# A change to a kernel

A Trainium2 kernel in raw Bass. Each change is traced through the code before it is run; then its result is given, and at the end why.

## The inputs

From the reference program:

~~~python
D_MODEL = 1024
BATCH = 1
SEQ = 256
DEPTH = 2
N_MIXERS = 2
N_RWKV_LAYERS = (DEPTH + 1) // 2
N_GMLP_LAYERS = DEPTH // 2
N_MEM = 256
RWKV_HEAD = 64
RWKV_HEADS = D_MODEL // RWKV_HEAD
LORA_DECAY = 64
LORA_AAA = 64
LORA_GATE = 160
GN_EPS = 64e-5
GMLP_CHUNK = 128
GMLP_WIDTH = 2 * D_MODEL
GMLP_GROUP_DIM = 128
GMLP_GROUPS = GMLP_WIDTH // GMLP_GROUP_DIM
XATTN_HEADS = 4
XATTN_HEAD_DIM = D_MODEL // XATTN_HEADS
D_FF = 2816
RMS_EPS = 1e-6
N_A_LAYERS = DEPTH // 2
N_B_LAYERS = DEPTH - N_A_LAYERS
A_HEADS = 8
A_KEY_DIM = 128
A_VAL_DIM = D_MODEL // A_HEADS
A_FORGET_DIM = A_HEADS * A_KEY_DIM
A_VAL_WIDTH = A_HEADS * A_VAL_DIM
A_IN_WIDTH = 2 * A_FORGET_DIM + 2 * A_VAL_WIDTH
A_CHUNK = 64
B_WINDOWS = (128, 512, 2048)
B_DILATIONS = (1, 4, 16)
B_GROUPS = 3
B_HEADS = 16
B_HEAD_DIM = D_MODEL // B_HEADS
B_QKV_WIDTH = B_GROUPS * B_HEADS * B_HEAD_DIM
B_BLOCK = 128
NUM_BUCKETS = 32
MAX_DISTANCE = 2048
EPS = 1e-6
_drawn_inputs = setup_inputs
def setup_inputs(seed=0):
    out = dict(first_inputs(seed))
    for name, value in second_inputs(seed + 1).items():
        if name != "x":
            out[name + "_2"] = value
    return out
def setup_inputs(seed=0):
    import zlib
    import numpy as np
    out = dict(_drawn_inputs(seed))
    spreads = {}
    factors = {'mem_norm': 4.624,
     'xattn_norm': 7.285,
     'rwkv_w1': 3.633,
     'rwkv_w2': 3.595,
     'rwkv_k_k': 2.846,
     'rwkv_ln_b': 6.795,
     'gmlp_v_norm': 5.664,
     'k_gain_2': 4.108,
     'b_q_gain_2': 3.857}
    for name, (base, spread) in spreads.items():
        noise = np.random.default_rng([zlib.crc32(name.encode()), seed]).standard_normal(out[name].shape)
        drawn = base * np.exp(spread * noise) if base else spread * noise
        out[name] = __import__('jax').numpy.asarray(drawn.astype(out[name].dtype))
    for name, factor in factors.items():
        out[name] = (out[name] * factor).astype(out[name].dtype)
    return out
~~~

## The kernel

This version passes the check below. Parts that the changes do not touch are left out, as marked.

~~~python
from contextlib import ExitStack
import math
import numpy as np
import concourse.bass as bass
from concourse import mybir
F32 = mybir.dt.float32
F32R = mybir.dt.float32r
I32 = mybir.dt.int32
ALU = mybir.AluOpType
ACT = mybir.ActivationFunctionType
AX = mybir.AxisListType
P = 128
T = 256
D = 1024
NC = D // P
F = 2816
FC = F // P
RING = 4
# ... lines 19 to 25 left out
    def done(self, ins, label):
        ins.then_inc(self.sem, 1)
        self.n += 1
        self.counts[label] = self.n
    def wait(self, eng, label):
        eng.wait_ge(self.sem, self.counts.get(label, 1))
# ... lines 32 to 38 left out
    at, out = 0, {}
# ... lines 40 to 54 left out
HEAD = 64
GROUPS = 3
# ... lines 57 to 95 left out
    st = []
# ... lines 97 to 122 left out
    base, row = 0, {8: 0, WIDE: 0}
    for s in out:
        s.base, s.row = base, row[s.width]
# ... lines 126 to 162 left out
        self.hi = sb("hi", [P, RING, WIDE * P], F32R)
        self.lo = sb("lo", [P, RING, WIDE * P], F32R)
# ... lines 165 to 173 left out
        self.base = -(-nc.sbuf_base // 64) * 64
# ... lines 175 to 195 left out
        self.bank = [ctx.enter_context(nc.psum_tensor(f"bank{b}", [P, 512], F32)) for b in range(8)]
# ... lines 197 to 200 left out
        self.slab_used = sem("slab_used")
        self.banks_freed = sem("banks_freed")
        self.h_hi, self.h_lo = sem("h_hi_ready"), sem("h_lo_ready")
        self.kv_hi, self.kv_lo = sem("kv_hi_ready"), sem("kv_lo_ready")
# ... lines 205 to 224 left out
        self.act_done = Steps(sem("mixer_activations"), counts.setdefault("mixer_activations", {}))
# ... lines 226 to 228 left out
    def at(self, name, offset, shape, dt=F32):
# ... lines 230 to 239 left out
class Shared:
# ... lines 241 to 294 left out
    def pe_slab(self, pe, s, bank, moving, ready=None, chunks=range(NC), first=True, whole=True, spare=3, parted=False):
        k, q = self.k, s % RING
        pe.wait_ge(k.lo_ready, s + 1)
        pe.wait_ge(k.banks_freed, RING + s + 1 - spare)
        out = bank[:, :T]
        for kc in chunks:
            if ready:
                ready(kc)
            xh, xl = moving(kc)
            wh, wl = (w[:, q, kc * P:(kc + 1) * P] for w in (k.hi, k.lo))
            last = kc == NC - 1
            pe.matmul(out, wh, xh, start=first and kc == 0, stop=False)
            if parted and kc == 3:
                self.pe_parted(pe, out, wh, xl)
            else:
                pe.matmul(out, wh, xl, start=False, stop=False)
            mm = pe.matmul(out, wl, xh, start=False, stop=last)
        if whole:
            mm.then_inc(k.slab_used, 1)
    def pe_keep_awake(self, pe, n, weights, moving=None):
# ... lines 315 to 325 left out
    def act_stage(self, act, st, follow=None, between=None, split_first=False):
# ... lines 327 to 335 left out
    def pe_stage(self, pe, st, moving, ready, between=None, after_first=None, rest=False, chunks_first=False, pair=False, entry=False):
        k = self.k
        def first_pair(middle):
            for chunks in (range(st.width - 1), range(st.width - 1, st.width)):
                if chunks.start and middle:
                    middle()
                for q in range(2):
# ... lines 343 to 346 left out
                    for kc in chunks:
                        ready(0, kc)
                        xh, xl = moving(0, kc)
                        wh, wl = (w[:, q, kc * P:(kc + 1) * P] for w in (k.hi, k.lo))
# ... lines 351 to 353 left out
                    if last:
                        mm.then_inc(k.slab_used, 1)
        def body(i, skip=0, parted=False):
            for q in range(skip, RING):
                s, kg = st.base + RING * i + q, q % st.per_tile
                pe.wait_ge(k.lo_ready, s + 1)
                if kg == 0:
                    pe.wait_ge(k.banks_freed, s + 1)
                out = k.bank[q - kg][:, :T]
                for kc in range(st.width):
                    if q < st.per_tile:
                        ready(kg, kc)
                    xh, xl = moving(kg, kc)
                    wh, wl = (w[:, q, kc * P:(kc + 1) * P] for w in (k.hi, k.lo))
# ... lines 368 to 374 left out
                mm.then_inc(k.slab_used, 1)
        def by_chunks():
            for kc in range(st.width):
                ready(0, kc)
                for q in range(RING):
                    if kc == 0:
                        pe.wait_ge(k.lo_ready, st.base + q + 1)
                        pe.wait_ge(k.banks_freed, st.base + q + 1)
                    xh, xl = moving(0, kc)
                    wh, wl = (w[:, q, kc * P:(kc + 1) * P] for w in (k.hi, k.lo))
# ... lines 385 to 387 left out
                    if kc == st.width - 1:
                        mm.then_inc(k.slab_used, 1)
# ... lines 390 to 429 left out
    def pe_first_stage(self, pe, st, pair=False, norm=None):
# ... lines 431 to 435 left out
        self.pe_stage_h(pe, st, entry=True)
    def pe_stage_h(self, pe, st, after_first=None, rest=False, pair=False, entry=False):
        k, n = self.k, self.split_n["pe"] - NC
        self.pe_stage(pe, st, lambda kg, kc: (k.Hh[:, kc, :], k.Hl[:, kc, :]),
                      lambda kg, kc: pe.wait_ge(k.h_lo, n + kc + 1), after_first=after_first, rest=rest, pair=pair, entry=entry)
    def dve_project(self, dve, st, dest, scaled=True, before=None, between=None):
# ... lines 442 to 444 left out
        def body(i, ahead):
            for q in range(RING):
                s = st.base + RING * i + q
                dve.wait_ge(k.slab_used, s + 1)
# ... lines 449 to 454 left out
                ins.then_inc(k.banks_freed, 1)
                self.dve_lo(dve, s + RING, q, ahead)
        run(dve, st, body, between)
    def prep(self, eng, e, src, gain, c, split=True, square=True, wait=None):
        k, twice = self.k, gain == "final_norm"
        ns, nq = self.split_n[e] + c, self.square_n[e] + c
        scale = k.both_gains[:, c:c + 1] if twice else k.v1(gain, c)
        if e == "act":
            if wait:
                wait(c)
            if split:
                if twice:
                    eng.wait_ge(k.both_ready, 2)
                eng.activation(k.Hh[:, c, :], src[:, c, :], ACT.Copy, scale=scale).then_inc(k.h_hi, 1)
# ... lines 469 to 472 left out
            if twice:
                if c >= 2:
                    eng.wait_ge(k.fsq_added, c - 1)
                eng.activation(k.FSQ[:, c % 2, :], src[:, c, :], ACT.Square, scale=k.v1(gain, c)).then_inc(k.fsq_ready, 1)
        else:
            if split:
                eng.wait_ge(k.h_hi, ns + 1)
                eng.scalar_tensor_tensor(k.Hl[:, c, :], src[:, c, :], scale,
                                         k.Hh[:, c, :].bitcast(F32), ALU.mult, ALU.subtract).then_inc(k.h_lo, 1)
# ... lines 482 to 510 left out
    def act_resid(self, act, st, gain, keys=False):
        k, split = self.k, gain not in UNSPLIT
        for c in range(NC):
# ... lines 514 to 518 left out
            if gain:
                self.prep(act, "act", k.X, gain, c, split,
                          wait=lambda _: act.wait_ge(k.banks_freed, RING + s + st.per_tile))
# ... lines 522 to 530 left out
    def dve_resid(self, dve, st, coef, gain, keys=False):
        k, split = self.k, gain not in UNSPLIT
        late = st.per_tile == 1
        def prepare(c):
            dve.wait_ge(k.banks_freed, RING + st.base + (c + 1) * st.per_tile)
            self.prep(dve, "dve", k.X, gain, c, split)
        for c in range(NC):
            s = st.base + c * st.per_tile
            dve.wait_ge(k.slab_used, s + st.per_tile)
            dve.scalar_tensor_tensor(k.X[:, c, :], k.bank[s % RING][:, :T], coef, k.X[:, c, :],
                                     ALU.mult, ALU.add).then_inc(k.banks_freed, st.per_tile)
# ... lines 542 to 552 left out
    def norm(self, eng, e, then=None):
# ... lines 554 to 560 left out
        elif e == "act":
# ... lines 562 to 564 left out
            eng.activation(k.STD[:], k.bank[4][:, :T], ACT.Sqrt, bias=k.col(C_EPS), scale=1.0 / D).then_inc(k.std_ready, 1)
# ... lines 566 to 571 left out
    def norm_twice(self, eng, e, then=None):
# ... lines 573 to 579 left out
        elif e == "act":
            eng.wait_ge(k.ss_ready, n + 1)
            eng.wait_ge(k.rstd_ready, n)
            eng.activation(k.STD[:], k.bank[4][:, :T], ACT.Sqrt, bias=k.both_gains[:, NC:NC + 1], scale=1.0 / D).then_inc(k.std_ready, 1)
            eng.activation(k.FSTD[:], k.bank[4][:, T:], ACT.Sqrt, bias=k.col(C_EPS), scale=1.0 / D).then_inc(k.fstd_ready, 1)
# ... lines 585 to 598 left out
    def norm_exp(self, eng, e):
        k, n = self.k, self.norm_n[e]
        if e == "act":
            eng.wait_ge(k.ss_ready, n + 1)
            eng.activation(k.STD[:], k.bank[4][:, :T], ACT.Ln, bias=k.col(C_EPS), scale=1.0 / D).then_inc(k.std_ready, 1)
            eng.wait_ge(k.std_ready, n + 1)
            eng.activation(k.R[:], k.STD[:], ACT.Exp, scale=-0.5).then_inc(k.rstd_ready, 1)
        self.norm_n[e] += 1
class FeedForward:
    def __init__(self, sh, name, order, nxt, keys_next=False, keys_now=False, normed_twice=False):
        self.sh, self.k, self.n, self.next_gain = sh, sh.k, order, nxt
# ... lines 610 to 614 left out
        sh, k = self.sh, self.k
# ... lines 616 to 621 left out
        done = 2 + FC * self.n
# ... lines 623 to 625 left out
    def act(self, act):
        sh, k, st = self.sh, self.k, self.st_in
# ... lines 628 to 630 left out
        def body(i, ahead, split_before=False):
            for j in range(2):
# ... lines 633 to 642 left out
                act.activation(k.Ah[:, bass.ds(m, 1), :].rearrange("p a t -> p (a t)"), k.act32[:, j, :],
                               ACT.Copy).then_inc(k.ah_ready, 1)
# ... lines 645 to 650 left out
    def dve(self, dve):
        sh, k, st = self.sh, self.k, self.st_in
# ... lines 653 to 661 left out
        def body(i, ahead, split_before=False, entry_banks=False):
            for j in range(2):
# ... lines 664 to 666 left out
                dve.wait_ge(k.slab_used, s + 1)
# ... lines 668 to 671 left out
                dve.wait_ge(k.slab_used, s + 2)
                dve.wait_ge(k.a_ready, g + 1)
                dve.tensor_tensor(k.up[:, j, :], up_bank[:, :T], k.R[:], ALU.mult).then_inc(k.banks_freed, 2)
                dve.wait_ge(k.silu_done, g + 3)
                dve.wait_ge(k.banks_freed, RING + s + 2)
# ... lines 677 to 694 left out
class Memory:
    def __init__(self, sh):
        self.sh, self.k, self.st = sh, sh.k, sh.stage["mem_kv"]
        k = sh.k
        self.M = k.at("mem_x", 88 * KB, [P, NC, T])
        self.VT = k.at("mem_vt", k.A0 + 8 * KB, [P, NC, T])
    def pe_half(self, pe, i):
        sh, k, n = self.sh, self.k, self.sh.split_n["pe"]
        s, half = i // 2, i % 2
        sh.pe_slab(pe, self.st.base + s, k.bank[s], lambda kc: (k.Hh[:, kc, :], k.Hl[:, kc, :]),
                   (lambda kc: pe.wait_ge(k.h_lo, n + kc + 1)) if s == 0 else None, chunks=range(4 * half, 4 * half + 4),
                   first=half == 0, whole=half == 1, spare=RING)
    def pe_rest(self, pe):
        sh = self.sh
        sh.split_n["pe"] += NC
        sh.pe_stage_h(pe, self.st, rest=True)
    def pe_values(self, pe):
        k = self.k
        for b in range(4):
            pe.wait_ge(k.banks_freed, RING + self.st.base + NC + 2 * b + 2)
# ... lines 715 to 729 left out
        st = self.st
        self.sh.act_hi(act, st.base + s + RING, s % RING, st.width if s + RING < st.slabs else st.ahead, (st.base + s) // RING + 1)
    def dve_slab(self, dve, s):
        sh, k, st = self.sh, self.k, self.st
        at, q = st.base + s, s % RING
# ... lines 735 to 737 left out
        dve.wait_ge(k.slab_used, at + 1)
        dve.tensor_tensor(out, k.bank[q][:, :T], k.R[:], ALU.mult).then_inc(k.banks_freed, 1)
        sh.dve_lo(dve, at + RING, q, st.width if s + RING < st.slabs else st.ahead)
    def act_values(self, act):
        k = self.k
        for b in range(4):
            k.pe_done.wait(act, f"mem.vt{b}")
            src = k.bank[4 + b][:].rearrange("p (c h j) -> p c h j", c=2, h=2)
            dst = k.memv[:, :, 2 * b * P:(2 * b + 2) * P].rearrange("p h (c j) -> p c h j", c=2)
            k.act_done.done(act.activation(dst, src, ACT.Copy), f"mem.v{b}")
class CrossAttention:
    HEADS, DH = 4, 256
    def __init__(self, sh, name, nxt):
        self.sh, self.k, self.name, self.next_gain = sh, sh.k, name, nxt
# ... lines 752 to 759 left out
        self.st = k.at(n + "st", a + 32 * KB, [P, 4, 4, 2])
    def pe(self, pe):
        sh, k, n = self.sh, self.k, self.name
        sh.pe_first_stage(pe, self.sq)
        def scores(h):
            pe.wait_ge(k.banks_freed, RING + self.sq.base + 2 * h + 2)
# ... lines 766 to 805 left out
        sh, k, n = self.sh, self.k, self.name
# ... lines 807 to 830 left out
        sh, k, n = self.sh, self.k, self.name
# ... lines 832 to 858 left out
class GatedMlp:
    G = 16
    def __init__(self, sh, name, nxt):
        self.sh, self.k, self.next_gain = sh, sh.k, nxt
# ... lines 863 to 867 left out
        self.VT = k.at("gVT", a + 32 * KB, [P, 2 * self.G, P])
# ... lines 869 to 878 left out
    def pe(self, pe):
        sh, k, G = self.sh, self.k, self.G
        sh.pe_first_stage(pe, self.uv, pair=True)
        def slab(s):
            sh.pe_slab(pe, self.uv.base + s, k.bank[s % RING], lambda kc: (k.Hh[:, kc, :], k.Hl[:, kc, :]), spare=RING, parted=s == 2)
# ... lines 884 to 887 left out
        def turn(b):
            k.dve_done.wait(pe, f"g.vn{2 * b + 1}")
            if b >= 2:
                k.act_done.wait(pe, f"g.vt{b - 2}")
# ... lines 892 to 895 left out
        def mix(b):
            k.act_done.wait(pe, f"g.vt{b}")
# ... lines 898 to 920 left out
    def act(self, act):
        sh, k, st, G = self.sh, self.k, self.uv, self.G
# ... lines 923 to 928 left out
        def gelu(s):
            act.wait_ge(k.banks_freed, RING + st.base + s + 1)
# ... lines 931 to 941 left out
        def turned(b):
            k.pe_done.wait(act, f"g.vt{b}")
# ... lines 944 to 966 left out
    def dve(self, dve):
        sh, k, st, G = self.sh, self.k, self.uv, self.G
        sh.norm(dve, "dve")
        dve.wait_ge(k.rstd_ready, sh.norm_n["dve"])
        def slab(s):
            dve.wait_ge(k.slab_used, st.base + s + 1)
            dve.wait_ge(k.gelu_done, s + 1)
            dve.tensor_tensor(self.TMP[:, s % RING, :], k.bank[s % RING][:, :T], k.R[:], ALU.mult).then_inc(k.banks_freed, 1)
            sh.dve_lo(dve, st.base + s + RING, s % RING, 8)
# ... lines 976 to 983 left out
        def scale(g):
# ... lines 985 to 1028 left out
class Hgrn2:
    H = 8
    def __init__(self, sh, name, nxt):
        self.sh, self.k, self.next_gain = sh, sh.k, nxt
# ... lines 1033 to 1036 left out
        self.VT = k.at("hVT", a + 40 * KB, [P, 2, D])
# ... lines 1038 to 1065 left out
    def pe(self, pe):
        sh, k, H = self.sh, self.k, self.H
# ... lines 1068 to 1071 left out
        def gram(n):
# ... lines 1073 to 1086 left out
            for b in range(self.quarters(n)):
                if n == 0:
                    k.act_done.wait(pe, f"h.vt{b}")
                elif n == 1:
                    k.dve_done.wait(pe, f"h.take0.{b}")
                elif n == 2:
                    pe.wait_ge(k.banks_freed, RING + g + NC)
# ... lines 1094 to 1099 left out
        def turn_values():
            pe.wait_ge(k.banks_freed, RING + g)
# ... lines 1102 to 1138 left out
    def act(self, act):
        sh, k, H = self.sh, self.k, self.H
# ... lines 1141 to 1145 left out
        st = sh.stage["hgrn_q"]
        def silu(i, q):
            act.wait_ge(k.banks_freed, RING + st.base + RING * i + q + 1)
# ... lines 1149 to 1170 left out
        sh.act_stage(act, st, silu, split_first=True)
        sh.act_stage(act, sh.stage["hgrn_f"])
        act.wait_ge(k.banks_freed, RING + sh.stage["hgrn_f"].base + NC)
# ... lines 1174 to 1187 left out
        for j in range(NC):
            split("g", j)
            if j == 1:
                for b in range(4):
                    k.pe_done.wait(act, f"h.vt{b}")
# ... lines 1193 to 1198 left out
        act.wait_ge(k.banks_freed, RING + sh.stage["hgrn_g"].base + NC)
# ... lines 1200 to 1219 left out
    def dve(self, dve):
        sh, k, H, C = self.sh, self.k, self.H, self.C
# ... lines 1222 to 1271 left out
        def slab(x, dst, j):
            s = sh.stage[f"hgrn_{x}"].base + j
            dve.wait_ge(k.slab_used, s + 1)
            dve.tensor_tensor(dst[:, j, :], k.bank[s % RING][:, :T], k.R[:], ALU.mult).then_inc(k.banks_freed, 1)
            sh.dve_lo(dve, s + RING, s % RING, 8)
# ... lines 1277 to 1337 left out
class Dilated:
    FIRST, ORDER = (tuple((x, g) for x in order for g in range(GROUPS)) for order in ("kqv", "qkv"))
    def __init__(self, sh, name, nxt):
        self.sh, self.k, self.next_gain = sh, sh.k, nxt
        k, a = sh.k, sh.k.A0
        nc = k.nc
        self.base = sh.stage["dil_k0"].base
# ... lines 1345 to 1350 left out
        self.VT = k.at("dVT", a + 24 * KB, [P, 2, GROUPS, P])
        self.S = k.at("dS", a + 27 * KB, [P, 2, 9, P])
        self.st = k.at("dst", a + 37 * KB, [P, 4, 2, 2])
# ... lines 1354 to 1356 left out
        self.RC = k.at("dRC", a + 39 * KB, [P, 2, 2])
        self.B = [k.at(f"dB{z}", (86 + 6 * z) * KB, [P, 2, GROUPS, T]) for z in range(2)]
        self.BT = k.at("dBT", 98 * KB, [BUCKETS + GROUPS, REACH])
        self.BL = k.at("dBL", 99 * KB + 512, [BUCKETS + GROUPS, 48])
# ... lines 1361 to 1366 left out
        k.loads_before += 32
    def order(self, c):
        return self.ORDER if c else self.FIRST
# ... lines 1370 to 1381 stand in the diff
            return k.bank[4 + e][:, g * T:(g + 1) * T] if g < 2 else k.bank[(6, 3)[e]][:, :T]
        return k.bank[4 + e][:, g * P:(g + 1) * P]
# ... lines 1384 to 1390 stand in the diff
        sh, k = self.sh, self.k
        for c in range(NC):
            for x, g in self.order(c):
                s = self.slab(c, x, g)
                sp.wait_ge(k.lo_ready, s - (RING - 1))
                sh.sp_slab(sp, s % RING, sh.stage[f"dil_{x}{g}"].row + c)
    def pe(self, pe):
        sh, k = self.sh, self.k
        n = sh.split_n["pe"]
        sh.split_n["pe"] += NC
        for c in range(NC):
            for i, (x, g) in enumerate(self.order(c)):
# ... lines 1403 to 1414 stand in the diff
                if c == 0 and i == 1:
                    sh.norm(pe, "pe")
# ... lines 1417 to 1420 left out
                if i - (2 if c else 4) in range(GROUPS):
# ... lines 1422 to 1436 left out
                    self.pe_scores(pe, c, 1)
        moving = lambda kc: (self.Oh[:, kc, :], self.Ol[:, kc, :])
# ... lines 1439 to 1448 stand in the diff
        self.pe_transposes(pe, last, 1)
        for m in range(1, 4):
            sh.pe_slab(pe, s + m, k.bank[m], moving, chunks=late, first=False, whole=False, spare=RING)
# ... lines 1452 to 1454 left out
        for m in range(4):
            sh.pe_slab(pe, s + m, k.bank[m], moving, ready, chunks=range(last - 1, last), first=False, whole=False, spare=RING)
        for m in range(4):
            sh.pe_slab(pe, s + m, k.bank[m], moving, ready, chunks=range(last, NC), first=False, spare=RING)
        for m in range(4, NC):
            sh.pe_slab(pe, s + m, k.bank[m % RING], moving, spare=RING)
    def pe_key_sums(self, pe, c):
# ... lines 1462 to 1464 left out
            k.act_done.wait(pe, f"d.pt{c - 1}.1")
        for g in range(GROUPS):
# ... lines 1467 to 1490 stand in the diff
        k.act_done.wait(pe, f"d.qsq{c}.{g}")
        if g == 0 and c >= 2:
            k.dve_done.wait(pe, f"d.ol{c - 2}")
        for half in range(2):
            at = 2 * (GROUPS * half + g)
# ... lines 1496 to 1516 left out
    def pe_transposes(self, pe, c, half):
# ... lines 1518 to 1523 left out
        for n, (b, j) in enumerate(places):
            ins = pe.transpose(k.bank[b][:, j * P:(j + 1) * P], self.S[:, n // per_head, 3 * half + n % per_head, :], k.ident)
# ... lines 1526 to 1532 stand in the diff
        n = GROUPS * (half + 1)
        for j in range(n):
            g, key_half = (j // 2, j % 2) if half else (j, 0)
            for e in range(2):
                f = slice(e * HEAD, (e + 1) * HEAD)
                ins = pe.matmul(k.bank[7][f, half * P:(half + 1) * P], self.VT[:, key_half, g, f],
                                self.PT[:, self.block(half, e, j), :], start=j == 0, stop=j == n - 1, skip_group_check=True)
        k.pe_done.done(ins, f"d.o{c}.{half}")
    def act(self, act):
        sh, k = self.sh, self.k
        d = lambda ins, label: k.act_done.done(ins, label)
        act.dma_start(self.BT[:], k.io["bias_table"]).then_inc(k.mixer_loads, 16)
        act.dma_start(self.BL[:], k.io["bias_rows"]).then_inc(k.mixer_loads, 16)
# ... lines 1546 to 1553 stand in the diff
                    d(act.activation(self.BR[:], k.bank[7][:48, :REACH], ACT.Copy), "d.bias")
                    k.act_done.wait(act, "d.bias")
                    act.dma_start(self.bias, self.BR[:]).then_inc(k.mixer_stores, 16)
# ... lines 1557 to 1559 left out
                    d(act.activation(self.RR[:], k.R[:, ::-1], ACT.Copy), "d.rr")
# ... lines 1561 to 1575 left out
                if c == 0 and i == 6:
                    k.pe_done.wait(act, "d.rc")
                    d(act.activation(self.RC[:].rearrange("p h n -> p (h n)"), k.bank[7][:, 12:16], ACT.Copy), "d.rc")
# ... lines 1579 to 1581 left out
                if c and i == 5:
                    self.act_probabilities(act, c - 1, 0)
                if i == (6 if c else 3):
# ... lines 1585 to 1590 stand in the diff
        self.act_probabilities(act, last, 1)
        self.act_probabilities(act, last, 0)
        self.act_heads(act, last)
        sh.act_resid(act, self.so, self.next_gain)
    def act_load(self, act, c):
# ... lines 1596 to 1598 left out
        for e in range(2):
            src = bass.AP(self.bias.tensor, (2 * c + e) * REACH, [[1, P], [16 * REACH, GROUPS], [1, T]])
            act.dma_start(self.B[c % 2][:, e], src).then_inc(k.pair_loaded[c % 2], 16)
    def act_squares(self, act, c, g):
        k = self.k
        act.wait_ge(k.banks_freed, RING + self.slab(c, "q", g) + 1)
# ... lines 1605 to 1607 left out
    def act_key_scales(self, act, c):
# ... lines 1609 to 1611 left out
        k.act_done.done(act.activation(self.RK[:, :2, :].rearrange("p g t -> p (g t)"), k.bank[5][:], ACT.Ln, bias=eps,
                                       scale=1.0 / HEAD), f"d.lk{c}")
        k.act_done.done(act.activation(self.RK[:, 2, :], k.bank[6][:, :T], ACT.Ln, bias=eps, scale=1.0 / HEAD), f"d.lk{c}")
        k.act_done.wait(act, f"d.lk{c}")
        k.act_done.done(act.activation(self.RK[:], self.RK[:], ACT.Exp, scale=-0.5), f"d.rk{c}")
    def act_query_scales(self, act, c):
        k = self.k
        k.pe_done.wait(act, f"d.qs{c}.{GROUPS - 1}")
        r = self.RQ[:, c % 2].rearrange("p h g e -> p (h g e)")
# ... lines 1621 to 1639 stand in the diff
        for e in range(2):
            s = self.S[:, e, 3 * half:3 + 6 * half, :]
            k.act_done.done(act.activation(s, s, ACT.Exp, bias=self.st[:, 1, half, e:e + 1],
                                           accum_out=self.st[:, 2, half, e:e + 1]), f"d.exp{c}.{half}")
    def act_probabilities(self, act, c, half):
        k, at = self.k, self.block(half, 0, 0)
        k.pe_done.wait(act, f"d.t{c}.{half}")
        for b, n in self.turned_banks(c, half):
            k.act_done.done(act.activation(self.PT[:, at:at + n, :], k.bank[b][:, :n * P].rearrange("p (a t) -> p a t", a=n),
                                           ACT.Copy), f"d.pt{c}.{half}")
# ... lines 1650 to 1654 left out
    def act_heads(self, act, c):
        k = self.k
        k.pe_done.wait(act, f"d.o{c}.0")
        k.act_done.done(act.activation(self.out(self.Oh, c), self.turned(), ACT.Copy), f"d.oh{c}")
    def dve(self, dve):
        sh, k = self.sh, self.k
        d = lambda ins, label: k.dve_done.done(ins, label)
        kg, qg = (k.vec[:, COL[n]:COL[n] + GROUPS] for n in ("k_gain", "q_gain"))
        d(dve.scalar_tensor_tensor(self.GG[:], kg, HEAD ** -0.5, qg, ALU.mult, ALU.mult), "d.gg")
        for c in range(NC):
            z = c % 2
            for i, (x, g) in enumerate(self.order(c)):
                s = self.slab(c, x, g)
                if c == 0 and x == "q" and g == 0:
                    k.act_done.wait(dve, "d.rr")
                if x != "v":
                    dve.wait_ge(k.slab_used, s + 1)
                    bank = self.bank(s)[:, :T]
                    if x == "k":
                        ins = dve.tensor_tensor(self.K[z][:, g, :], bank, k.RKV[:], ALU.mult)
                    else:
                        ins = dve.tensor_tensor(self.Q[z][:, g, :], bank[:, ::-1], self.RR[:], ALU.mult)
                    ins.then_inc(k.banks_freed, 1)
                    if g == GROUPS - 1:
                        dve.wait_ge(k.banks_freed, RING + s + 1)
# ... lines 1680 to 1741 left out
class Rwkv7:
# ... lines 1743 to 1748 left out
        self.sh, self.k, self.next_gain = sh, sh.k, nxt
        k = sh.k
        self.st = {x: sh.stage[f"rwkv_{x}"] for x in "rkvo"}
# ... lines 1752 to 1785 left out
        self.D = [k.at(f"rD{z}", (s + 16 * z + 8) * KB, [P, 4, CHUNK]) for z in range(2)]
        self.DT = [k.at(f"rDT{z}", (s + 16 * z + 9) * KB, [P, 4, CHUNK]) for z in range(2)]
        self.AX = [k.at(f"rAX{z}", (s + 16 * z + 10) * KB, [P, 2, 4, HEAD]) for z in range(2)]
        self.VT = [k.at(f"rVT{z}", (s + 16 * z + 12) * KB, [P, 2, P]) for z in range(2)]
# ... lines 1790 to 1807 left out
    def pe(self, pe):
        sh, k, st = self.sh, self.k, self.st
# ... lines 1810 to 1812 left out
        def project(x, between=None):
            hi, lo = self.split[x]
            sh.pe_stage(pe, st[x], lambda kg, kc: (hi[:, kc, :], lo[:, kc, :]),
                        lambda kg, kc: k.dve_done.wait(pe, f"r.rlo{kc}" if x == "r" else f"r.{x}lo"), between,
# ... lines 1817 to 1822 left out
        for c in range(NC):
            for i, (w, src) in enumerate(((self.W1, self.XW), (self.A1, self.XA))):
                ins = pe.matmul(k.bank[5][i * 64:(i + 1) * 64, :T], w[:, c, :], src[:, c, :], start=c == 0, stop=c == NC - 1,
                                skip_group_check=True)
        k.pe_done.done(ins, "r.l1wa")
        k.dve_done.wait(pe, "r.xg1")
        for x, bank, cols in (("g", 7, slice(0, P)), ("h", 4, slice(P, 2 * P))):
# ... lines 1830 to 1846 left out
        for j in range(2):
            for pair in range(4):
# ... lines 1849 to 1851 left out
                pe.matmul(k.bank[4 + pair][:, j * T:(j + 1) * T], self.G2[:, f], self.LG[:, 0, :], start=True, stop=False,
                          skip_group_check=True)
            for pair in range(4):
                r = slice(pair * self.TAIL, (pair + 1) * self.TAIL)
                ins = pe.matmul(k.bank[4 + pair][:, j * T:(j + 1) * T], self.G2T[r, j, :], self.LG[r, 1, :], start=False, stop=True,
                                skip_group_check=True)
# ... lines 1858 to 1860 left out
        hi, lo = self.split["k"]
# ... lines 1862 to 1895 left out
    def pe_values(self, pe, n):
        k, sh, base = self.k, self.sh, self.st["v"].base
        hi, lo = self.split["v"]
        def part(s, half):
# ... lines 1900 to 1912 left out
            chunks = range(NC) if half is None else range(4 * half, 4 * half + 4)
# ... lines 1914 to 1921 left out
        k, sh, c = self.k, self.sh, NC - 1
# ... lines 1923 to 1970 left out
    def pe_before(self, pe, c):
        k, z, AR = self.k, c % 2, self.ar(c)
        def l():
# ... lines 1974 to 1976 left out
            elif c:
                k.dve_done.wait(pe, "r.max2")
                k.dve_done.wait(pe, "r.g2b0")
                pe.wait_ge(k.banks_freed, RING + self.st["v"].base + 5)
# ... lines 1981 to 1995 left out
        def g1():
            if c == 0:
                pe.wait_ge(k.banks_freed, RING + self.st["v"].base)
            elif c == 1:
                pe.wait_ge(k.banks_freed, RING + self.st["v"].base + 6)
# ... lines 2001 to 2007 left out
        def t1():
            if c >= 2:
                k.dve_done.wait(pe, f"r.ys{c - 2}")
            elif c:
                k.act_done.wait(pe, "r.t10")
                pe.wait_ge(k.banks_freed, RING + self.st["v"].base + 8)
            else:
                pe.wait_ge(k.banks_freed, RING + self.st["v"].base + 1)
# ... lines 2016 to 2019 left out
        def t2():
            if c >= 2:
                k.dve_done.wait(pe, f"r.ht{c - 2}")
            elif c:
                k.act_done.wait(pe, "r.t20")
                pe.wait_ge(k.banks_freed, RING + self.st["v"].base + 7)
# ... lines 2026 to 2042 left out
    def pe_invert(self, pe, c):
        k, z = self.k, c % 2
        D, DT, LN = self.D[z], self.DT[z], self.LN[z]
        steps = {}
        units = [(en, hf, i) for en in range(2) for hf in range(2) for i in range(2)]
        for lv in range(1, self.LEVELS + 1):
            def product(out, left, right):
                return pe.matmul(out, left, right, start=True, stop=True, skip_group_check=True)
            def e(lv=lv):
                if lv == 1:
                    if c == 0:
                        pe.wait_ge(k.banks_freed, RING + self.st["v"].base + 3)
# ... lines 2055 to 2078 left out
    def pe_after(self, pe, c):
        k, z, AR = self.k, c % 2, self.ar(c)
        AX, VT, BKT, LN, MQ = self.AX[z], self.VT[z], self.BKT[z], self.LN[z], self.MQ[z]
# ... lines 2082 to 2158 left out
        def y():
# ... lines 2160 to 2165 left out
            for hf in range(2):
                for e in range(2):
                    out = k.bank[7][e * 64:(e + 1) * 64, hf * P:(hf + 1) * P]
                    pe.matmul(out, AX[:, 1, 2 * hf + e, :], LN[:, hf, e, 1, :], start=True, stop=False, skip_group_check=True)
                    ins = pe.matmul(out, VT[:, hf, e * 64:(e + 1) * 64], MQ[:, hf, e, 1, :], start=False, stop=True,
                                    skip_group_check=True)
            k.pe_done.done(ins, f"r.y{c}")
        return {"x1": x1, "w": w, "gt": gt, "u": u_, "z1": lambda: zj(1), "z2": lambda: zj(2), "ys": ys, "ht": ht, "y": y}
    def act(self, act):
        sh, k, st = self.sh, self.k, self.st
# ... lines 2176 to 2215 left out
        for s in range(NC):
            self.act_high(act, "k", s)
            if s == 1:
                act.wait_ge(k.banks_freed, RING + st["k"].base + 1)
# ... lines 2220 to 2245 left out
        base = self.st[x].base
# ... lines 2247 to 2267 left out
        after, before, pre, post = 0 <= a < NC, 0 <= b < NC, p < NC, 0 <= o < NC
# ... lines 2269 to 2339 left out
    def dve(self, dve):
        sh, k, st = self.sh, self.k, self.st
# ... lines 2342 to 2365 left out
        def low(x, src):
            for half in range(2):
                sl = slice(4 * half, 4 * half + 4)
                k.act_done.wait(dve, f"r.{x}hi{half}")
# ... lines 2370 to 2447 left out
    def dve_slab(self, dve, x, s):
        k = self.k
        dve.wait_ge(k.slab_used, self.st[x].base + s + 1)
        bank, out = (s % RING, self.K) if x == "k" else (self.VALUE_BANKS[s], self.V)
        dve.tensor_copy(out[:, s, :], k.bank[bank][:, :T]).then_inc(k.banks_freed, 1)
# ... lines 2453 to 2572 left out
        sh, k, st = self.sh, self.k, self.st
# ... lines 2574 to 2589 left out
    def pool_round(self, pool, n):
# ... lines 2591 to 2595 left out
        def chunks(t):
# ... lines 2597 to 2654 left out
def program(nc, io, blocks, counts):
    with ExitStack() as ctx:
        k = Resources(nc, ctx, io, counts)
        sh = Shared(k, blocks)
# ... lines 2659 to 2661 left out
        sh.memory = memory
# ... lines 2663 to 2665 left out
        def _(sp):
# ... lines 2667 to 2682 left out
            sp.wait_ge(k.banks_freed, RING + sh.n_slabs)
# ... lines 2684 to 2713 left out
        def _(dve):
            dve.sem_inc(k.banks_freed, RING)
            dve.sem_inc(k.silu_done, 2)
            dve.sem_inc(k.a_ready, 2)
            dve.sem_inc(k.al_ready, 2)
            dve.sem_inc(k.gelu_done, RING)
# ... lines 2720 to 2737 left out
def by_feature(a):
    return np.ascontiguousarray(a.reshape(T, -1, P).transpose(2, 1, 0))
def column(a):
    return a.reshape(-1, P).T
def slabs(w, group, tiles=None):
    k, n = w.shape
    s = w.reshape(k // (P * group), group, P, n // P, P).transpose(3, 0, 2, 1, 4)
# ... lines 2745 to 2753 stand in the diff
         "w0": a["rwkv_w0"][0], "a0": a["rwkv_a0"][0], "k_k": a["rwkv_k_k"][0], "k_a": a["rwkv_k_a"][0],
         "r_k": a["rwkv_r_k"][0].reshape(-1), "ln_w": a["rwkv_ln_w"][0], "ln_b": a["rwkv_ln_b"][0],
         "lb0": a["a_lb_logits_2"][0], "lb1": a["a_lb_logits_2"][1], "v_norm": a["gmlp_v_norm"][0],
         "a_out_gain": a["a_out_gain_2"][0], "k_gain": np.tile(a["k_gain_2"], (1, 2)).reshape(-1),
         "q_gain": np.tile(a["b_q_gain_2"][0], (1, 2)).reshape(-1)}
# ... lines 2759 to 2775 left out
         "gmlp_o": a["gmlp_w_o"][0], "hgrn_o": a["a_w_out_2"][0],
         "dil_o": a["b_w_o_2"][0]}
# ... lines 2778 to 2783 stand in the diff
        w[f"hgrn_{x}"] = hg[:, j * D:(j + 1) * D]
    for layer in range(2):
# ... lines 2786 to 2789 left out
    gate_up = np.arange(2 * FC).reshape(2, FC).T.reshape(-1)
    w8, w11 = [], []
    for st in plan(blocks)[0]:
        if st.name.startswith("ffn_in"):
# ... lines 2794 to 2801 stand in the diff
    extra_layout(out, a)
    return {n: np.ascontiguousarray(x) for n, x in out.items()}
def extra_layout(out, a):
    out["ws"] = a["gmlp_w_s"][0].transpose(2, 0, 1)
    out["bs"] = a["gmlp_b_s"][0].reshape(-1)
# ... lines 2807 to 2830 left out
~~~

## The check

Each version is built for the chip and then run in the instruction-level simulator with its race detector on. The run must end, and the outputs must be finite and agree with the reference within bounds. A version can fail by a data race, a semaphore race, a deadlock, NaN or inf, wrong values, a read of memory that it has not written, or a refusal by the build. The simulator fills memory that was never written with NaN and refuses most reads of bytes that still belong to an earlier tile.

## Change 1, to the kernel above

~~~diff
--- before.py
+++ after.py
@@ -1370,12 +1370,7 @@
     def slab(self, c, x, g):
         return self.base + 9 * c + self.order(c).index((x, g))
     def bank(self, s):
-        c, i = divmod(s - self.base, 9)
-        return self.k.bank[(8 * c + i) % 3]
-    def value_banks(self, c):
-        return [self.k.bank[(8 * c + 6 + half) % 3][:, :GROUPS * P] for half in range(2)]
-    def spare(self, c, i):
-        return 4 if c and i < 2 else 3
+        return self.k.bank[(s - self.base) % 3]
     def score_bank(self, half, e, g):
         k = self.k
         if half:
@@ -1384,7 +1379,7 @@
     def turned_banks(self, c, half):
         if half:
             return (4, 4), (5, 4), (6, 4)
-        return ((3, 3), (4, 3)) if c < NC - 1 else ((4, 3), (5, 3))
+        return ((3, 4), (4, 2)) if c < NC - 1 else ((4, 4), (5, 2))
     def block(self, half, e, j):
         return (6 * e if half else 12 + 3 * e) + j
     def sp(self, sp):
@@ -1403,12 +1398,12 @@
                 s = self.slab(c, x, g)
                 if x == "q":
                     sh.pe_slab(pe, s, self.bank(s), lambda kc: (k.Hh[:, kc, :], k.Hl[:, kc, :]),
-                               (lambda kc: pe.wait_ge(k.h_lo, n + kc + 1)) if c == g == 0 else None, spare=self.spare(c, i))
+                               (lambda kc: pe.wait_ge(k.h_lo, n + kc + 1)) if c == g == 0 else None)
                 elif x == "v":
-                    self.pe_value_slab(pe, c, s, g)
+                    self.pe_value_slab(pe, s)
                 else:
                     sh.pe_slab(pe, s, self.bank(s), lambda kc: (k.Kh[:, kc, :], k.Kl[:, kc, :]),
-                               (lambda kc: pe.wait_ge(k.kv_lo, kc + 1)) if c == i == 0 else None, spare=self.spare(c, i))
+                               (lambda kc: pe.wait_ge(k.kv_lo, kc + 1)) if c == i == 0 else None)
                 if c == 0 and i == 0:
                     pe.wait_ge(k.mixer_loads, self.loads)
                     k.pe_done.done(pe.matmul(k.bank[7][:48, :REACH], self.BL[:], self.BT[:], start=True, stop=True), "d.bias")
@@ -1439,10 +1434,10 @@
         ready = lambda kc: k.dve_done.wait(pe, f"d.ol{kc}")
         s, last = self.so.base, NC - 1
         early, late = range(last - 2), range(last - 2, last - 1)
-        sh.pe_slab(pe, s + 1, k.bank[1], moving, ready, chunks=early, whole=False, spare=5)
+        sh.pe_slab(pe, s, k.bank[0], moving, ready, chunks=early, whole=False)
         self.pe_scores(pe, last, 0)
-        sh.pe_slab(pe, s + 2, k.bank[2], moving, chunks=early, whole=False, spare=5)
-        sh.pe_slab(pe, s, k.bank[0], moving, chunks=early, whole=False, spare=1)
+        for m in range(1, 3):
+            sh.pe_slab(pe, s + m, k.bank[m], moving, chunks=early, whole=False)
         k.dve_done.wait(pe, f"d.add{last}.1")
         sh.pe_slab(pe, s + 3, k.bank[3], moving, chunks=early, whole=False, spare=RING)
         sh.pe_slab(pe, s, k.bank[0], moving, ready, chunks=late, first=False, whole=False)
@@ -1467,24 +1462,18 @@
             out = k.bank[5][:, g * T:(g + 1) * T] if g < 2 else k.bank[6][:, :T]
             ins = pe.matmul(out, k.head_ones, self.KSQ[:, g, :], start=True, stop=True)
         k.pe_done.done(ins, f"d.ks{c}")
-    def pe_value_slab(self, pe, c, s, n):
+    def pe_value_slab(self, pe, s):
         k, q = self.k, s % RING
-        banks = self.value_banks(c)
         pe.wait_ge(k.lo_ready, s + 1)
-        if n == 0:
-            pe.wait_ge(k.banks_freed, RING + s - 1)
-        at = 0
-        while at < NC:
-            kc, g = divmod(NC * n + at, GROUPS)
-            m = min(GROUPS - g, NC - at)
-            wh, wl = (w[:, q, at * P:(at + m) * P] for w in (k.hi, k.lo))
+        pe.wait_ge(k.banks_freed, RING + s - 2)
+        for kc in range(NC):
+            wh, wl = (w[:, q, kc * P:(kc + 1) * P] for w in (k.hi, k.lo))
             for half in range(2):
-                out = banks[half][:, g * P:(g + m) * P]
+                out = self.bank(s)[:, half * P:(half + 1) * P]
                 xh, xl = (x[:, kc, half * P:(half + 1) * P] for x in (k.Kh, k.Kl))
                 pe.matmul(out, xh, wh, start=kc == 0, stop=False, skip_group_check=True)
                 pe.matmul(out, xh, wl, start=False, stop=False, skip_group_check=True)
                 ins = pe.matmul(out, xl, wh, start=False, stop=kc == NC - 1, skip_group_check=True)
-            at += m
         ins.then_inc(k.slab_used, 1)
     def pe_query_sums(self, pe, c, g):
         k = self.k
@@ -1526,7 +1515,7 @@
         k.pe_done.done(ins, f"d.t{c}.{half}")
     def pe_output(self, pe, c, half):
         k = self.k
-        k.act_done.wait(pe, f"d.vt{c}")
+        k.act_done.wait(pe, f"d.vt{c}.2")
         k.act_done.wait(pe, f"d.pt{c}.{half}")
         if c < NC - 1:
             k.act_done.wait(pe, f"d.lq{c + 1}")
@@ -1546,8 +1535,6 @@
         for c in range(NC):
             for i, (x, g) in enumerate(self.order(c)):
                 s = self.slab(c, x, g)
-                if i == 8:
-                    self.act_values(act, c)
                 sh.act_hi(act, s + RING, s % RING, 8, s // RING + 1)
                 if c == 0 and i == 1:
                     k.pe_done.wait(act, "d.bias")
@@ -1585,6 +1572,11 @@
                     self.act_key_scales(act, c)
                 if c and i == 7:
                     self.act_heads(act, c - 1)
+                if i == 7:
+                    self.act_values(act, c, 0)
+                    self.act_values(act, c, 1)
+                if i == 8:
+                    self.act_values(act, c, 2)
         last = NC - 1
         self.act_exp(act, last, 1)
         self.act_exp(act, last, 0)
@@ -1621,19 +1613,20 @@
         k.act_done.done(act.activation(r, k.bank[7][:, :12], ACT.Ln, bias=k.col(C_EPS), scale=1.0 / HEAD), f"d.lq{c}")
         k.act_done.wait(act, f"d.lq{c}")
         k.act_done.done(act.activation(r, r, ACT.Exp, scale=-0.5), f"d.rq{c}")
-    def act_values(self, act, c):
-        k, n = self.k, self.base + 9 * c
-        act.wait_ge(k.slab_used, n + 9)
-        act.wait_ge(k.banks_freed, RING + n + 6)
+    def act_values(self, act, c, g):
+        k, s = self.k, self.slab(c, "v", g)
+        act.wait_ge(k.slab_used, s + 1)
+        act.wait_ge(k.banks_freed, RING + s)
         if c:
             k.pe_done.wait(act, f"d.o{c - 1}.0")
         else:
             k.act_done.wait(act, "d.rc")
-        for half, bank in enumerate(self.value_banks(c)):
-            ins = act.activation(self.VT[:, half].rearrange("p g f -> p (g f)"), bank, ACT.Copy, scale=self.RC[:, half, 0:1])
-            k.act_done.done(ins, f"d.vt{c}")
-        k.act_done.wait(act, f"d.vt{c}")
-        act.sem_inc(k.banks_freed, 3)
+        for half in range(2):
+            ins = act.activation(self.VT[:, half, g, :], self.bank(s)[:, half * P:(half + 1) * P], ACT.Copy,
+                                 scale=self.RC[:, half, 0:1])
+            k.act_done.done(ins, f"d.vt{c}.{g}")
+        k.act_done.wait(act, f"d.vt{c}.{g}")
+        act.sem_inc(k.banks_freed, 1)
     def act_exp(self, act, c, half):
         k = self.k
         k.dve_done.wait(act, f"d.nmax{c}.{half}")
@@ -2745,9 +2738,6 @@
     if tiles is not None:
         s = s[tiles]
     return s.reshape(-1, P, group * P)
-def value_slabs(w, n):
-    w = w.reshape(NC, P, GROUPS, NC, P).transpose(3, 0, 2, 1, 4).reshape(NC, GROUPS, NC, P, P)
-    return w[:, n].transpose(0, 2, 1, 3).reshape(NC, P, NC * P)
 def lay_out(a, blocks):
     a = {n: np.asarray(v) for n, v in a.items()}
     v = {"mem_norm": a["mem_norm"], "final_norm": a["final_norm"], "kv_norm": a["kv_norm_2"],
@@ -2778,6 +2768,7 @@
     for g in range(GROUPS):
         w[f"dil_q{g}"] = a["b_w_q_2"][0][:, g * D:(g + 1) * D]
         w[f"dil_k{g}"] = a["w_kv_2"][:, g * D:(g + 1) * D]
+        w[f"dil_v{g}"] = a["w_kv_2"][:, (GROUPS + g) * D:(GROUPS + g + 1) * D]
     for j, x in enumerate("rkv"):
         w[f"rwkv_{x}"] = rkv[:, j * D:(j + 1) * D]
     for j, x in enumerate("qfig"):
@@ -2794,8 +2785,6 @@
             w8.append(slabs(ffn[int(st.name[-1])][0], 8, gate_up))
         elif st.name.startswith("ffn_out"):
             w11.append(slabs(ffn[int(st.name[-1])][1], WIDE))
-        elif st.name.startswith("dil_v"):
-            w8.append(value_slabs(a["w_kv_2"][:, GROUPS * D:], int(st.name[-1])))
         else:
             w8.append(slabs(w[st.name], 8))
     out["w8"], out["w11"] = np.concatenate(w8), np.concatenate(w11)
~~~

### Trace

1. The diff, hunk by hunk.
- Hunk 1: `bank(s)` becomes `(s - self.base) % 3`; `value_banks` and `spare` are removed. PSUM banks 0 to 2.
- Hunk 2: `turned_banks` for half 0 becomes `(3, 4), (4, 2)`, and `(4, 4), (5, 2)` for the last c.
- Hunk 3: q and k slabs use the default `spare=3`; `pe_value_slab(pe, s)`.
- Hunk 4: the output stage's early slabs run in the order s, s+1, s+2, with `spare=3`.
- Hunk 5: `pe_value_slab` writes both key halves of one group into `bank(s)`, columns 0:128 and 128:256, and waits on `banks_freed >= RING + s - 2`.
- Hunk 6: `pe_output` waits on `d.vt{c}.2`.
- Hunks 7 and 8: `act_values` moves; groups 0 and 1 at i == 7, group 2 at i == 8, at the end of the loop body.
- Hunk 9: `act_values(act, c, g)` reads `bank(s)`, writes `VT[:, half, g, :]`, adds 1 to `banks_freed`.
- Hunks 10 to 12: `value_slabs` is removed, `w["dil_v{g}"]` goes through `slabs(w, 8)`.

2. Bank rotation. With b = `self.base`, slab b + 9c + i lands in bank i % 3, since 9 is a multiple of 3. Both orders end in v, so i = 6, 7, 8 are v0, v1, v2 in banks 0, 1, 2. `banks_freed` starts at RING = 4 and gains one per slab read. `pe_slab` waits for `RING + s + 1 - 3` = RING + s − 2, meaning slabs up to s − 3 are freed. Slab s − 3 is the previous user of the same bank. `pe_value_slab` waits for the same number. For c = 1, i = 0 (s = b+9, bank 0) the wait covers b+6, which is v0 of c = 0. For c = 7, i = 8 (b+71) it covers b+68. Reuse is ordered.

3. Can increments of `banks_freed` arrive out of order? ACT waits for `RING + s` before freeing value slab s, so all earlier slabs are counted first. ACT frees b+6, b+7, b+8 in turn, each after `act_done.wait(act, f"d.vt{c}.{g}")`. DVE frees slab b+9 after `slab_used >= b+10`, and that slab needs only `banks_freed >= RING + b + 7`, that is v0 freed. So DVE's increment for b+9 could land before ACT's for b+7 or b+8 unless DVE has another wait. PE's slab b+9 also needs `lo_ready >= b+10`, which does not depend on v1 or v2 being freed. With b+9 counted early, ACT's wait for `RING + b + 8` or PE's wait for slab b+11 (`RING + b + 9`, meant to cover v2 in bank 2) could be met by the wrong increment. The original avoided this with one `sem_inc(..., 3)` and its spare counts. In the loop for c ≥ 1 the printed DVE lines show no such wait; the lines that DVE runs for v slabs are left out. A semaphore race is possible here, at c = 1 at the earliest.

4. Accumulation in `pe_value_slab`. First trip, kc = 0, slab b+6, bank 0:
- half 0: `pe.matmul(out, xh, wh, start=kc == 0, ...)` with start true on columns 0:128, all 128 partitions; two more matmuls add.
- half 1: the same line with start true on columns 128:256 of the same bank.
The Trainium skill, PSUM — Partial Sum Buffer, states that a first matmul clears the written-bits of the whole 2 KiB bank on the quadrants it writes, so a second open group in that bank and quadrant makes the first group's next matmul overwrite instead of add. Half 1's start therefore clears the bits of columns 0:128.
- kc = 1, half 0: `start=False`, bits clear, so `xh·wh` overwrites the kc = 0 partial sum; the following matmuls add.
- kc = 1, half 1: bits were set after the last clear, so it adds correctly.
- kc = 7: half 0 holds chunks 1 to 7 only; half 1 holds all eight.
In the old code the halves went to different banks. There, start was true for kc = 0, which at n = 0, at = 0 covered g = 0, m = 3, the full 384 columns in one matmul, so no group was cut. The new layout loses one eighth of the contraction for values of keys 0 to 127, in every group and every c. `skip_group_check=True` is passed, so the printed lines ask for this not to be stopped by a group check. The values are finite and wrong on every schedule.

5. Weight layout. `slabs(w, 8)` of the D × D block gives rows [c][p][kc·128 + j], matching `w[:, q, kc*P:(kc+1)*P]` as the moving operand. Output [128 tokens, 128 features] fits the half. `st.name` `dil_v0` now finds a key in `w`. Closed.

6. `turned_banks`. `act_probabilities` copies n blocks per bank into `PT[:, at:at+n]`; 4 + 2 = 6 blocks, as 3 + 3 was. Four blocks of 128 fp32 fill 512 columns, one bank. The building of `places` in `pe_transposes` and the advance of `at` are left out. Banks 3, 4, 5 are the same set as before.

7. Deadlock in ACT. At i = 7, after `act_hi` for s + 4, ACT waits on `slab_used >= b+7` then `b+8`, and on `d.o{c-1}.0`, which `act_heads(c-1)` already waited on just above. For c = 0 `d.rc` is done at i = 6. Slab b+8 needs b+5 freed, by DVE. Slab b+9 needs v0, freed at i = 7. At i = 8 `act_hi` for b+12 waits for the ring slot of b+8; its body is left out. `pe_output(c)` needs `d.vt{c}.2`, issued at i = 8 of c, before it. No cycle shows.

8. Output stage. s = b+72; slab s in bank 0 waits for `RING + s − 2`, covering b+69 (v0, bank 0); s+1 covers b+70 in bank 1; s+2 covers b+71 in bank 2. Each matches.

9. Step 3 worked further. ACT frees v0 at i = 7 of c = 0 (count RING+b+7). PE runs b+9 after b+8; DVE frees it on `slab_used >= b+10`. ACT's increments for v1 and v2 are not before this in any printed chain: `lo_ready >= b+10` comes from `act_hi` at i = 5. ACT's wait for `RING + b + 8` at g = 2 follows its own v1 increment, so it is sound. PE's wait for slab b+11, `RING+b+9`, can be met by v1 plus DVE's b+9 with v2 not yet read. Whether DVE's left-out lines after the v slabs order it behind `d.vt` is not shown.

10. Weighing. The lost kc = 0 chunk of step 4 is certain on every schedule and arises at c = 0, i = 6, but shows only when outputs are compared. The unordered increments of steps 3 and 9 are possible and depend on left-out DVE lines; if open, they would be reported during the run. The certain fault ranks first: the forecast is finite but wrong values.

Verdict before the run: it gives wrong values (chance of passing: 4 in 100).

### Result

The version failed with a semaphore race.

~~~text
SemaphoreRace: DVE (I-10102) increments semaphore 107:banks_freed from 601 to 602 and is not ordered after PE (I-24430)'s wait for it >= 601, which can be met by Activation (I-5182) (incremented it to 601) and also by this update: on hardware the wait may pass after either.
~~~

## Trying a fix

Step 9 names this race: Activation's 601 frees v2, slab 596; DVE's 602 frees slab 597; PE's wait for 601 belongs to slab 599. DVE must wait for `RING + s` before its first free. Step 4's clearing is mended too: each half finishes before the next starts.

~~~diff
--- before.py
+++ after.py
@@ -1467,8 +1467,8 @@
         pe.wait_ge(k.lo_ready, s + 1)
         pe.wait_ge(k.banks_freed, RING + s - 2)
-        for kc in range(NC):
-            wh, wl = (w[:, q, kc * P:(kc + 1) * P] for w in (k.hi, k.lo))
-            for half in range(2):
-                out = self.bank(s)[:, half * P:(half + 1) * P]
+        for half in range(2):
+            out = self.bank(s)[:, half * P:(half + 1) * P]
+            for kc in range(NC):
+                wh, wl = (w[:, q, kc * P:(kc + 1) * P] for w in (k.hi, k.lo))
                 xh, xl = (x[:, kc, half * P:(half + 1) * P] for x in (k.Kh, k.Kl))
                 pe.matmul(out, xh, wh, start=kc == 0, stop=False, skip_group_check=True)
@@ -1663,4 +1663,6 @@
                 if x != "v":
                     dve.wait_ge(k.slab_used, s + 1)
+                    if c and i == 0:
+                        dve.wait_ge(k.banks_freed, RING + s)
                     bank = self.bank(s)[:, :T]
                     if x == "k":
~~~

At each new c the DVE's first increment now follows the ACT's v2 increment, so PE's wait counts only the right frees. The swapped loops leave no open sum when half 1 starts. The new wait could close a cycle only if ACT, at i == 8, waited for a later DVE step in a left-out line; no printed line does. The other risk is a left-out line of the transposes or of the output stage that does not fit the new banks. Chance of passing: 84 in 100.

The patched version passed the check.

The pass shows that the check reports no semaphore race and that the outputs agree; the patched version was not run on a chip. The new wait cures the race, but gives up DVE's read of the next slab beside ACT's v2 copy. "DVE must wait" is too strong: `act_values(act, c, 2)` back ahead of `sh.act_hi` would likely order it too. The loop swap, untested alone, gives up the interleaved halves.

## Why change 1 failed

A counted wait must not be open to an increment ordered neither after it nor after the increments it counts; the message names DVE's as such an increment. Before the change `act_values` stood ahead of `sh.act_hi` at i == 8, which likely ordered DVE through `dve_lo` (body left out). On a chip PE could write bank 2 while ACT reads it: by the Trainium skill, PSUM — Partial Sum Buffer, a collision error with wrong reads.

The trace in hindsight. The forecast was wrong. Step 9 found the pair: "PE's wait for slab b+11, `RING+b+9`, can be met by v1 plus DVE's b+9". Step 10 then called it "possible" and put the wrong values first. The message objects to the missing order whatever the schedule, and it comes during the run, before outputs are compared.

Step 9 left open whether DVE is ordered "behind `d.vt`". The diff renames the label to `d.vt{c}.{g}` and touches no DVE line, so DVE cannot wait on the new label; the printed path to the increment has only the `slab_used` wait. That no left-out line orders it through another wait is shown only by the message.

Step 3 credited the original to "one `sem_inc(..., 3)` and its spare counts" unchecked. Spare counts govern PE's waits, and the original's count of 4 for slab b+9 did not order DVE's free of it behind ACT's `sem_inc(..., 3)`. Step 3 also listed ACT's wait for `RING + b + 8` as open to the wrong increment; step 9 rightly withdrew that, since the wait follows ACT's own v1 increment. Step 2's "Reuse is ordered" is false for slab b+11 in bank 2: the count stands for slab b+8 only if the frees come in slab order. No step asked what was lost when v2's `act_values` moved from before `sh.act_hi` to after it. Step 4's lost chunk follows from the code and the written-bits rule, and the patched version removes it, but no run showed it alone.

To carry over. When a change moves one engine's increment of a counting semaphore that another engine also increments, check that the other engine's next increment is still ordered after it, or else after each wait that counts it, including orders that rested on where the moved block stood. An increment that is ordered after neither and can meet such a wait is reported during the run, ahead of wrong values.
